# A change to a kernel

A Trainium2 kernel in raw Bass. Each change is traced through the code before it is run; then its result is given, and at the end why.

## The inputs

From the reference program:

~~~python
D_MODEL = 2048
BATCH = 1
SEQ = 256
DEPTH = 1
CHUNK = 64
HEAD_DIM = 128
SWA_Q_HEADS = 8
SWA_KV_HEADS = 2
WINDOW = 128
WINDOW_CHUNKS = WINDOW // CHUNK
SB_HEADS = 8
SB_BLOCK = 128
DN_HEADS = 8
DN_CONV = 4
SWA_Q_W = SWA_Q_HEADS * HEAD_DIM
SWA_KV_W = SWA_KV_HEADS * HEAD_DIM
SB_W = SB_HEADS * HEAD_DIM
DN_W = DN_HEADS * HEAD_DIM
IN_WIDTHS = (SWA_Q_W, SWA_KV_W, SWA_KV_W,
             SB_W, SB_W, SB_W,
             3 * DN_W, DN_HEADS, DN_HEADS, DN_W,
             D_MODEL, D_MODEL, D_MODEL)
N_IN = sum(IN_WIDTHS)
N_GROUPS = 4
EXPERTS_PER_GROUP = 8
N_EXPERTS = N_GROUPS * EXPERTS_PER_GROUP
TOP_K = 2
D_EXPERT = 512
MOE_BLOCK = 128
PLE_DIM = 256
kernel_name = "hybrid_swa_stickbreak_gdn_hiermoe"
~~~

The reference program's inputs, by name, type and shape:

~~~text
x: float32 [1, 256, 2048]
p: float32 [1, 1, 256, 256]
mix_norm: float32 [1, 2048]
w_in: float32 [1, 2048, 14864]
swa_q_norm: float32 [1, 128]
swa_k_norm: float32 [1, 128]
swa_sinks: float32 [1, 8]
sb_q_norm: float32 [1, 128]
sb_k_norm: float32 [1, 128]
dn_conv: float32 [1, 4, 3072]
dn_a_log: float32 [1, 8]
dn_dt_bias: float32 [1, 8]
dn_out_norm: float32 [1, 128]
w_branch_a: float32 [1, 1024, 2048]
w_branch_b: float32 [1, 1024, 2048]
w_branch_c: float32 [1, 1024, 2048]
w_out: float32 [1, 2048, 2048]
ffn_norm: float32 [1, 2048]
w_group: float32 [1, 2048, 4]
b_group: float32 [1, 4]
w_router: float32 [1, 2048, 32]
b_router: float32 [1, 32]
w_e_gate: float32 [1, 32, 2048, 512]
w_e_up: float32 [1, 32, 2048, 512]
w_e_down: float32 [1, 32, 512, 2048]
ple_norm: float32 [1, 2048]
w_ple_gate: float32 [1, 2048, 2048]
w_ple_proj: float32 [1, 256, 2048]
~~~

## The kernel

This version passes the check below. Parts that the changes do not touch are left out, as marked.

~~~python
import concourse.bass as bass
from concourse import mybir
from contextlib import ExitStack
F32 = mybir.dt.float32
F32R = mybir.dt.float32r
I32 = mybir.dt.int32
ALU = mybir.AluOpType
ACT = mybir.ActivationFunctionType
AX = mybir.AxisListType
ds = bass.ds
P = 128
D = 2048
KT = D // P
S = 256
TT = S // P
CH = 64
NCH = S // CH
NH = 8
SWQ, SWK, SWV = 0, 1024, 1280
SBQ, SBK, SBV = 1536, 2560, 3584
DNQ, DNK, DNV, DNAB, DNZ = 4608, 5632, 6656, 7680, 7696
GATE = 8720
N_IN = GATE + 3 * D
NE, NG, EPG = 32, 4, 8
DE = 512
WIN = 32
NSLOT = 2 * S
PLE = 256
HS = P ** -0.5
EPS = 1e-6
BIG = 1e30
F_NGC, F_BETA, F_BEG, F_KD, F_SINK, F_CONV = 0, 2, 4, 6, 8, 9
NF = 21
SMALL = 20
EXP_LN_SET = 6
PAIRS, PRO = 4, 4
NG_U, NU = 72, 88
def gate_units(i):
    return range(4) if i == 0 else range(6 * i - 2, 6 * i + 2)
def branch_units(i):
    return range(6 * i + 8, 6 * i + 10) if i < 11 else range(70, 72)
def out_units(n):
    return range(NG_U + 4 * n, NG_U + 4 * n + 4)
FIRST = 17
TRANSPOSE_AT = (26, 44, 62, 73)
PL_PIECE = (0, 1, 3, 4)
CHUNK_BANK = (0, 1, 2, 3, 4, 5, 0, 1)
ACC_BANK = (6, 4, 2, 0)
CHUNK_ORDER = (0, 1, 4, 5, 2, 3, 6, 7)
def hybrid_trunk(nc, x, p, mix_norm, w_in, swa_q_norm, swa_k_norm, swa_sinks, sb_q_norm, sb_k_norm, dn_conv,
                 dn_a_log, dn_dt_bias, dn_out_norm, w_branch_a, w_branch_b, w_branch_c, w_out, ffn_norm, w_group,
                 b_group, w_router, b_router, w_e_gate, w_e_up, w_e_down, ple_norm, w_ple_gate, w_ple_proj, out):
    ctx = ExitStack()
    with ctx:
        def sb(name, shape, dt=F32):
            return ctx.enter_context(nc.sbuf_tensor(name, shape, dt))
        sems = {}
        base = {name: (group, i) for group, names in (
            ("pool_step", ("iota", "ident", "consts")),
            ("pe_step", ("ksw_ss", "rows_bc", "abT", "vT", "ab_tok", "gc", "lT_mm", "logits", "pT_mm", "counts", "places", "slots")),
            ("act_step", ("x_rms0", "x_rms", "ksw_sq", "ksw_rt", "v_raw", "abT_sb", "vt_sw", "ab_sp", "gc_exp", "x1_rms", "gexps")),
            ("dve_step", ("eps", "rb", "kT_sw", "ab_v", "g", "gc_sb", "maxes", "chosen", "pT", "windows",
                          "jobs"))) for i, name in enumerate(names)}
        base.update(x3T_in=("xnT_in", 8))
        for b in range(PAIRS):
            base[f"ufull{b}"] = (f"full{b}", 16 * (1 + 2 * NH))
        base["u_hi"], base["u_lo"] = ("w_hi", PRO + 8 * NH), ("v_lo", 4 * NH + 2)
        for b in PL_PIECE:
            base[f"plfull{b}"] = (f"mfull{b}", 16 * (NE // 2 if b < 2 else NE))
        def sem(name):
            name = base.get(name, (name, 0))[0]
            if name not in sems:
                sems[name] = ctx.enter_context(nc.semaphore(name))
            return sems[name]
        def event(name, n):
            name, before = base.get(name, (name, 0))
            return sem(name), n + before
# ... lines 78 to 80 left out
        x_tok = sb("x_tok", [P, TT, D])
        xnT_at = -(-nc.sbuf_base // 32) * 32
        xnT = sb("xnT", [P, KT, S])
        mo_at = -(-nc.sbuf_base // 32) * 32
# ... lines 85 to 92 left out
        def tmp(n):
            for a in arenas:
                if a[1] + n <= a[2]:
                    a[1] += n
                    return a[0][:, a[1] - n:a[1]]
            raise MemoryError(n)
        cv, ex = tmp(768), tmp(768)
        sq_sb, r_sb, qk_sb, qk_dn, vt_sw, sq_dn, r_dn = (tmp(512) for _ in range(7))
        am, smx = tmp(384), tmp(384)
        r_sw = tmp(256)
        za, sp = tmp(384), tmp(384)
        sq_sw, q_sw, decT, attnT, vb = (tmp(256) for _ in range(5))
        pT = tmp(384)
        kbg, kdec, eG, nwT, state = (tmp(P) for _ in range(5))
        pm, n21 = (tmp(P).rearrange("p (t n) -> p t n", t=TT) for _ in range(2))
        yt = tmp(S).rearrange("p (a t n) -> p a t n", a=2, t=TT)
        ez, v_sw, vn, raw_z, raw_sw, raw_v, v_sb = (tmp(256) for _ in range(7))
        nT, inv = (tmp(S).rearrange("p (t n) -> p t n", t=TT) for _ in range(2))
        powT = tmp(S).rearrange("p (t a n) -> p t a n", t=TT, a=2)
        abw, abT = r_dn[:, 0:S], r_dn[:, S:2 * S]
        abw = abw.rearrange("p (t n) -> p t n", t=KT)
        v_sb = v_sb.rearrange("p (t n) -> p t n", t=TT)
        vt_sw = vt_sw.rearrange("p (g n) -> p g n", g=2)
        raw_sb = sb("raw_sb", [P, 2, S])
        raw_dn = sb("raw_dn", [P, 3, 3 + S])
        kT_sw = sb("kT_sw", [P, 2, S])
        hs = sb("hs", [P, F_CONV])
        hc = sb("hc", [P, NF - F_CONV])
        sm = sb("sm", [P, 16])
        head = sb("head", [P, NF, NH])
        gt = q_sw[:, 0:128].rearrange("p (i n) -> p i n", i=8)
        rows = sb("rows", [1, 64])
        rb = sb("rb", [P, 64])
        gains = sb("gains", [P, 8])
        ng, ngf, ngp, ngr = (sb(n, [P, KT]) for n in ("ng", "ngf", "ngp", "ngr"))
        rs2 = sb("rs2", [P, 8])
        convw = sb("convw", [P, 24, 4])
        epsb = sb("epsb", [P, 1])
        ident, ones, nones, negL, upper = (sb(n, [P, P]) for n in ("ident", "ones", "nones", "negL", "upper"))
        scan_masks = sb("scan_masks", [P, 4 * P])
        capdn, nmask, cumc, sufc = (scan_masks[:, P * i:P * i + P] for i in range(4))
        pin = scan_masks[:].rearrange("p (j n) -> p j n", j=2)
        capsb, masksw = sb("capsb", [P, 3, P]), sb("masksw", [P, 3, P])
        iota = sb("iota", [P, NSLOT + WIN])
        ioi = xnT[:, :, :].rearrange("p t s -> p (t s)")[:, 0:NSLOT + WIN].bitcast(I32)
        wr = sb("wr", [P, KT, NG + NE])
        lg = sb("lg", [P, TT, NG + NE])
        desc = sb("desc", [P, NG + NE])
# ... lines 141 to 164 left out
        assert xnT_at == x_tok_at + 4 * KT * S
        xhl = nc.alloc_sbuf_tensor_at("xhl", [P, 2, KT, S], F32R, offset=x_tok_at)
        xh, xl = xhl[:, 0], xhl[:, 1]
        wh = [nc.alloc_sbuf_tensor_at(f"wh{p}", [P, KT, P], F32R, offset=ring_at + 8192 * (PAIRS + p)) for p in range(PAIRS)]
        wl = [nc.alloc_sbuf_tensor_at(f"wl{p}", [P, KT, P], F32R, offset=ring_at + 8192 * p) for p in range(PAIRS)]
        x3h = nc.alloc_sbuf_tensor_at("x3h", [P, KT, S], F32R, offset=mo_at + 4 * 4096)
        x3l = nc.alloc_sbuf_tensor_at("x3l", [P, KT, S], F32R, offset=xnT_at)
        plh = [nc.alloc_sbuf_tensor_at(f"plh{i}", [P, 8, 512], F32R, offset=o) for i, o in enumerate((hp_at, ring_at + 16384 * 2))]
        pll = [nc.alloc_sbuf_tensor_at(f"pll{i}", [P, 8, 512], F32R, offset=ring_at + 16384 * PL_PIECE[i]) for i in range(4)]
        abh, abl = (nc.alloc_sbuf_tensor_at(n, [P, KT, 16], F32R, offset=mo_at + 4 * o) for n, o in (("abh", 8192), ("abl", 8448)))
        uh, ul = ([w[:].rearrange("p t n -> p (t n)").rearrange("p (k n) -> p k n", k=4) for w in ws] for ws in (wh, wl))
        oh = nc.alloc_sbuf_tensor_at("oh", [P, 3, NH, S], F32R, offset=ring_at + 4 * 16384)
        ol = nc.alloc_sbuf_tensor_at("ol", [P, 3, NH, S], F32R, offset=mo_at + 4 * 4096)
        mh = nc.alloc_sbuf_tensor_at("mh", [P, KT, S], F32R, offset=mo_at)
        ml = nc.alloc_sbuf_tensor_at("ml", [P, KT, S], F32R, offset=hp_at)
        esig = [ring[:, 22528 + 512 * t:23040 + 512 * t] for t in range(TT)]
        macc = [ring[:, 23552 + 512 * t:24064 + 512 * t] for t in range(TT)]
        m_flat = [ring[:, 4096 * i:4096 * i + 4096].rearrange("p (a n) -> p a n", a=1) for i in range(6)]
        m_flat += [xnT[:, :, :].rearrange("p t s -> p (t s)").rearrange("p (a n) -> p a n", a=1),
# ... lines 184 to 186 left out
        NPL = 8
# ... lines 188 to 191 left out
        bank = [ctx.enter_context(nc.psum_tensor(f"bank{i}", [P, 512], F32)) for i in range(8)]
        BLOCKS = (slice(0, CH), slice(CH, P))
# ... lines 194 to 199 left out
        w_in_v = w_in.rearrange("a (t p) n -> p (a t) n", p=P)
# ... lines 201 to 208 left out
        def tile_cols(s, h):
            return (DNQ, DNK, DNV, SBV, SBQ, SBK, DNZ, SWQ)[s] + h * P
        ctx.enter_context(nc.allow_non_contiguous_dma(reason="small parameters by partition"))
        block = ctx.enter_context(nc.Block())
        @block.sync
        def _(sp):
            for t in range(TT):
                sp.dma_start(x_tok[:, t, :], x.rearrange("a (t p) n -> p (a t) n", p=P)[:, t, :]).then_inc(sem(f"x_in{t}"), 16)
            sp.dma_start(ng[:], mix_norm.rearrange("a (t p) -> p (a t)", p=P)).then_inc(sem("ng_in"), 16)
            for s, c in enumerate((SWK, SWK + P, SWV, SWV + P)):
                sp.dma_start(slot[s], w_in_v[:, :, c:c + P]).then_inc(sem(f"full{s}"), 16)
            small = [(abw[:], w_in_v[:, :, DNAB:DNAB + 16]),
                     (rows[0:1, 0:8], dn_dt_bias), (rows[0:1, 8:16], dn_a_log), (rows[0:1, 16:24], swa_sinks),
                     (rows[0:1, 24:28], b_group), (rows[0:1, 28:60], b_router),
                     (gains[:, 0:1], swa_q_norm.rearrange("a p -> p a")),
                     (gains[:, 1:2], swa_k_norm.rearrange("a p -> p a")),
                     (gains[:, 2:3], sb_q_norm.rearrange("a p -> p a")),
                     (gains[:, 3:4], sb_k_norm.rearrange("a p -> p a")),
                     (gains[:, 4:5], dn_out_norm.rearrange("a p -> p a")),
                     (ngf[:], ffn_norm.rearrange("a (p t) -> p (a t)", p=P)),
                     (ngp[:], ple_norm.rearrange("a (t p) -> p (a t)", p=P)),
# ... lines 230 to 233 left out
            for i, (to, of) in enumerate(small):
                sp.dma_start(to, of).then_inc(sem("small_in"), 16)
            assert len(small) == SMALL
            for s in range(8):
                sp.wait_ge(*event("tile_mm", s + 1))
                sp.dma_start(slot[s % PAIRS], w_in_v[:, :, ds(tile_cols(s, 0), P)]).then_inc(sem(f"full{s % PAIRS}"), 16)
            with sp.Fori(1, NH) as h:
                for s in range(8):
# ... lines 242 to 262 left out
            def expert_piece(i, e, odd=0):
                if isinstance(e, int) and e == 0 and i < 2:
                    return sp.dma_start(m_flat[i], weu_v[:, ds(e, 1), i * 4096:i * 4096 + 4096])
                if isinstance(e, int) and e == 0 and i < 4:
                    return sp.dma_start(m_flat[i], weg_v[:, ds(e, 1), (i - 2) * 4096:(i - 2) * 4096 + 4096])
                if i < 2:
                    return sp.dma_start(m_flat[i + 6 * odd], weg_v[:, ds(e, 1), i * 4096:i * 4096 + 4096])
                if i < 4:
                    return sp.dma_start(m_flat[i], weu_v[:, ds(e, 1), (i - 2) * 4096:(i - 2) * 4096 + 4096])
                return sp.dma_start(m_down[i - 4], wed_v[:, ds(e, 1), 2 * (i - 4):2 * (i - 4) + 2, :])
            for u in range(NU):
                unit_load(u)
                if u == 74:
# ... lines 276 to 278 left out
                    sp.wait_ge(*event("unit_mm", gate_units(11)[3] + 1))
                    sp.dma_start(x_tok[:], x.rearrange("a (t p) n -> p (a t) n", p=P)).then_inc(sem("x_in"), 16)
                if u in (78, 80):
                    i = 4 + (u - 78) // 2
# ... lines 283 to 293 left out
            def blocks_before(e):
                return sp.value_load(jobs[0:1, 1, ds(e, 1)], min_val=1, max_val=64)
            def later_pieces(h, odd):
                e = 2 * h + odd
                if not (isinstance(h, int) and h == 0):
                    before = blocks_before(e - 1)
                    for i in range(2):
                        sp.wait_ge(*event(f"mused{i}", before))
                        expert_piece(i, e, odd).then_inc(sem(f"mfull{i + 6 * odd}"), 16)
                before = blocks_before(e)
                for i in range(2, 6):
                    sp.wait_ge(*event(f"mused{i}" if i < 5 else "y_mm", before))
                    expert_piece(i, e).then_inc(sem(f"mfull{i}"), 16)
# ... lines 307 to 320 left out
                for t in range(TT):
                    sp.wait_ge(*event("result", 2 * n + t + 1))
                    sp.dma_start(out_v[:, t, n * 512:n * 512 + 512], x_tok[:, t, n * 512:n * 512 + 512])\
                      .then_inc(sem("stored"), 16)
            sp.wait_ge(*event("stored", 16 * 8))
        @block.gpsimd
        def _(pool):
            sel_ = pool.affine_select
            pool.iota(ioi, pattern=[[1, NSLOT + WIN]], base=0, channel_multiplier=0)
            pool.memset(ident[:], 0.0)
            pool.memset(ones[:], 1.0)
            pool.memset(nones[:], -1.0)
            pool.memset(capsb[:], 0.0)
            pool.memset(capdn, 0.0)
            pool.memset(masksw[:], 0.0)
            pool.drain()
            pool.tensor_copy(iota[:], ioi).then_inc(sem("iota"), 1)
            sel_(out=ident[:], in_=ident[:], compare_op=ALU.not_equal, fill=1.0, base=0, pattern=[[-1, P]],
                 channel_multiplier=1).then_inc(sem("ident"), 1)
            sel_(out=negL[:], in_=nones[:], compare_op=ALU.is_ge, fill=0.0, base=0, pattern=[[-1, P]], channel_multiplier=1)
            sel_(out=upper[:], in_=ones[:], compare_op=ALU.is_gt, fill=0.0, base=0, pattern=[[1, P]], channel_multiplier=-1)
            for b in (0, 2):
                sel_(out=capsb[:, b, :], in_=capsb[:, b, :], compare_op=ALU.is_gt, fill=-BIG, base=0,
                     pattern=[[1, P]], channel_multiplier=-1)
            sel_(out=capdn, in_=capdn, compare_op=ALU.is_ge, fill=-BIG, base=0, pattern=[[1, P]], channel_multiplier=-1)
            sel_(out=nmask, in_=nones[:], compare_op=ALU.is_gt, fill=0.0, base=0, pattern=[[1, P]], channel_multiplier=-1)
            sel_(out=cumc, in_=ones[:], compare_op=ALU.is_ge, fill=0.0, base=0, pattern=[[1, P]], channel_multiplier=-1)
            sel_(out=sufc, in_=ones[:], compare_op=ALU.is_gt, fill=0.0, base=0, pattern=[[-1, P]], channel_multiplier=1)
            pool.drain()
            pool.memset(masksw[CH:P, 1, CH:P], -BIG)
            pool.drain()
            pool.memset(masksw[0:CH, 0, CH:P], -BIG)
            pool.memset(masksw[0:CH, 2, CH:P], -BIG)
            pool.drain()
            pool.memset(masksw[:, 1, 0:CH], -BIG)
            pool.tensor_scalar(desc[:, 0:NG], iota[:, 0:NG], -1.0, float(NG), ALU.mult, ALU.add)
            pool.tensor_scalar(desc[:, NG:NG + NE], iota[:, 0:NE], -1.0, float(NE), ALU.mult, ALU.add)
            pool.tensor_scalar(thr[:], iota[0:NE, 0:8], float(WIN), float(WIN), ALU.mult, ALU.add)
            pool.drain().then_inc(sem("consts"), 1)
            def lo(p, t):
                pool.wait_ge(*event("w_hi", t + 1))
                pool.tensor_tensor(wl[p][:], slot[p], wh[p][:], ALU.subtract).then_inc(sem("w_lo"), 1)
            for k in range(0, KT, 4):
                pool.wait_ge(*event("x_hi", k // 4 + 1))
                pool.tensor_tensor(xl[:, k:k + 4, 0:P], xnT[:, k:k + 4, 0:P], xh[:, k:k + 4, 0:P], ALU.subtract)\
                    .then_inc(sem("x_lo0"), 1)
            lo(1, 1)
            pool.wait_ge(*event("small_in", 16 * SMALL))
            pool.tensor_copy(abh[:], abw)
            pool.drain()
            pool.tensor_tensor(abl[:], abw, abh[:], ALU.subtract).then_inc(sem("ab_parts"), 1)
            def lo_pieces(p, t):
                pool.wait_ge(*event("w_hi", t + 1))
                for k in range(0, KT, 4):
                    i = pool.tensor_tensor(wl[p][:, k:k + 4, :], slot[p][:, k:k + 4, :], wh[p][:, k:k + 4, :], ALU.subtract)
                i.then_inc(sem("w_lo"), 1)
            for s in range(1, 8, 2):
                lo_pieces(s % PAIRS, s + PRO)
            with pool.Fori(1, NH) as h:
                for s in range(1, 8, 2):
                    lo_pieces(s % PAIRS, 8 * h + s + PRO)
            lo_pieces(1, 8 * NH + 1 + PRO)
            pool.wait_ge(*event("jobs", 1))
            pool.memset(swT, 0.0)
            pool.memset(ysb, 0.0)
            pool.drain().then_inc(sem("y"), 1)
        @block.tensor
        def _(pe):
            mm = pe.matmul
            pe.wait_ge(*event("ident", 1))
            def transposes(src, ready, evac, base):
                for i in range(8):
                    t, k = i // 4, 4 * (i % 4)
                    if i % 4 == 0:
                        pe.wait_ge(*event(ready, base // 4 + t + 1))
                    if i >= 4:
                        pe.wait_ge(*event(evac, base + i - 3))
                    for j in range(4):
                        m = pe.transpose(bank[2 + i % 4][:, j * P:j * P + P], src(t, k + j), ident[:])
                    m.then_inc(sem(evac + "_in"), 1)
# ... lines 401 to 418 left out
            for g in range(2):
                tile(bank[0][:, g * S:g * S + S], g, g, ("w_lo" if g else "v_lo", 1)).then_inc(sem("tile_mm"), 1)
            tile(bank[1][:, 0:S], 2, 2, ("v_lo", 2)).then_inc(sem("tile_mm"), 1)
            pe.wait_ge(*event("ksw_sq", 1))
            mm(bank[2][:], ones[:], sq_sb, start=True, stop=True).then_inc(sem("ksw_ss"), 1)
            tile(bank[1][:, S:2 * S], 3, 3, ("v_lo", 3)).then_inc(sem("tile_mm"), 1)
            pe.wait_ge(*event("small_in", 16 * SMALL))
            pe.wait_ge(*event("consts", 1))
            mm(bank[6][:, 0:60], ones[0:1, :], rows[0:1, 0:60], start=True, stop=True).then_inc(sem("rows_bc"), 1)
            pe.wait_ge(*event("ab_parts", 1))
            for i, (w_, x_) in enumerate(((abh, xh), (abh, xl), (abl, xh))):
                for k in range(KT):
                    m = mm(bank[7][0:16, 0:S], w_[:, k, :], x_[:, k, :], start=(i + k == 0), stop=(i == 2 and k == KT - 1))
            m.then_inc(sem("abT"), 1)
            pe.wait_ge(*event("v_raw", 1))
            for i in range(2 * TT):
                m = pe.transpose(bank[3][:, i * P:i * P + P], sq_dn[:, i * P:i * P + P], ident[:])
            m.then_inc(sem("vT"), 1)
            PIECES = ((0, 6), (6, 12), (12, 20), (20, 32))
            def wide(h, q, hold=None):
                s = q // 4
                p, to = s % PAIRS, bank[s % 2]
                if q % 4 == 0:
                    if not (isinstance(h, int) and 8 * h + s < 2):
                        pe.wait_ge(*event("raw", 8 * h + s - 1))
                    pe.wait_ge(*event("w_hi", 8 * h + s + PRO + 1))
                for i in range(*PIECES[q % 4]):
                    if i == KT:
                        pe.wait_ge(*(event("v_lo", 4 * h + s // 2 + 4) if s % 2 == 0 else event("w_lo", 4 * h + s // 2 + 2)))
                    if hold and i == PIECES[q % 4][1] - 1:
                        hold()
                    if i < KT:
                        m = mm(to[:].rearrange("p (a n) -> p a n", a=2), wh[p][:, i, :], xhl[:, :, i, :], start=(i == 0), stop=False,
                               skip_group_check=True)
                    else:
                        m = mm(to[:, 0:S], wl[p][:, i - KT, :], xh[:, i - KT, :], start=False, stop=(i == 2 * KT - 1),
                               skip_group_check=True)
                if q % 4 == 3:
                    m.then_inc(sem("tile_mm"), 1)
# ... lines 458 to 578 left out
                dense(30)
                dense(31)
                pe.wait_ge(*event("dn_osq", n))
                mm(bank[5][:, 0:S], ones[:], sq_dn[:, 0:S], start=True, stop=True).then_inc(sem("dn_oss"), 1)
            pe.wait_ge(*event("kT_sw", 1))
            wide(0, 0)
            pe.wait_ge(*event("abT_sb", 1))
            pe.wait_ge(*event("rb", 1))
            for t in range(TT):
                m = pe.transpose(bank[6][:, 64 + 16 * t:80 + 16 * t], abT[0:16, t * P:t * P + P], ident[0:16, 0:16])
            m.then_inc(sem("ab_tok"), 1)
            for q in range(1, 5):
                wide(0, q)
            pe.wait_ge(*event("g", 1))
            mm(bank[7][:, 0:16], cumc, gt[:, 4, :], start=True, stop=True)
            mm(bank[7][:, 16:32], sufc, gt[:, 4, :], start=True, stop=True).then_inc(sem("gc"), 1)
            for q in range(5, 32):
                wide(0, q)
                if q % 2 == 0 and q // 2 - 3 < 8:
# ... lines 598 to 603 left out
            with pe.Fori(1, NH) as h:
                mix(h - 1, h, lambda q, hold=None: wide(h, q, hold))
            def unit(u, to, hi, lo, k0, first, last, a=0, b=24, hold=None):
                p = u % PAIRS
                steps = [(x_, w_, t, k) for x_, w_ in ((hi, uh), (lo, uh), (hi, ul)) for t in range(TT) for k in range(4)]
# ... lines 609 to 623 left out
            def gate_unit(i, j, a=0, b=24, hold=None):
                unit(gate_units(i)[j], bank[2 * (i % 2):2 * (i % 2) + 2], lambda k, t: xh[:, k, tok(t)],
                     lambda k, t: xl[:, k, tok(t)], 4 * j, j == 0, j == 3, a, b, hold)
            def first_gates(q, hold=None):
                if q == 0:
                    pe.wait_ge(*event("raw", 8 * NH))
                if q == FIRST:
                    pe.wait_ge(*event("sb_out", NH))
                i, q0, n = (0, 0, FIRST) if q < FIRST else (1, FIRST, 32 - FIRST)
                at, end = 96 * (q - q0) // n, 96 * (q - q0 + 1) // n
                while at < end:
                    b = min(end, at // 24 * 24 + 24)
                    gate_unit(i, at // 24, at % 24, b - at // 24 * 24, hold if b == end else None)
                    at = b
            mix(NH - 1, NH, first_gates)
            def gate(i):
                if i >= 2:
                    pe.wait_ge(*event("gsig", 2 * i - 2))
                for j in range(4):
                    gate_unit(i, j)
            def branch(i):
                b = i % 3
                if i == 11:
                    pe.wait_ge(*event("mT_lo", 6))
                elif i >= 1:
                    pe.wait_ge(*event("prod", 2 * i))
                if i < 3:
                    pe.wait_ge(*event("o_hi", b + 1))
                    pe.wait_ge(*event("o_lo", b + 1))
                for j in range(2):
                    unit(branch_units(i)[j], bank[6:8] if i in (0, 11) else bank[4:6], lambda k, t: oh[:, b, k, tok(t)],
                         lambda k, t: ol[:, b, k, tok(t)], 4 * j, j == 0, j == 1)
            def merged_transposes(n):
                for t in range(TT):
                    pe.wait_ge(*event("merging", 6 * n + 5 + t))
                    if n:
                        pe.wait_ge(*event("mT_lo", 2 * n - 1 + t))
                    for j in range(4):
                        m = pe.transpose(bank[6 + t][:, j * P:j * P + P], macc[t][:, j * P:j * P + P], ident[:])
                    m.then_inc(sem("mT_in"), 1)
# ... lines 664 to 669 left out
            def x1_transposes(n):
                for t in range(TT):
                    pe.wait_ge(*event("x1", 2 * n + t + 1))
                    if n:
                        pe.wait_ge(*event("x1T", 2 * n - 1 + t))
                    for j in range(4):
                        m = pe.transpose(bank[4 + t][:, j * P:j * P + P], x_tok[:, t, (4 * n + j) * P:(4 * n + j) * P + P], ident[:])
                    m.then_inc(sem("x1T_in"), 1)
            def part_logits(n):
                pe.wait_ge(*event("x1T", 2 * n + 2))
                for k in range(4):
                    m = mm(bank[6][0:NG + NE, 0:S], wr[:, 4 * n + k, :], x1T[n % 2][:, k, :], start=(n + k == 0),
                           stop=(n == 2 and k == 3))
                if n == 2:
                    m.then_inc(sem("lT_mm"), 1)
                else:
                    m.then_inc(sem("lT_part"), 1)
# ... lines 687 to 716 left out
            O = rt[:, 6]
# ... lines 718 to 728 left out
            mm(bank[2][:, 32:64], nwb, upper[0:NE, 0:NE], start=True, stop=True)
            mm(bank[2][:, 64:96], nwb, ident[0:NE, 0:NE], start=True, stop=True).then_inc(sem("slots"), 1)
            def combine(v, t):
                if t == 0:
                    pe.wait_ge(*event("y", v))
                pe.wait_ge(*event("x2", 2 * v - 1 + t))
                for j in range(4):
                    m = mm(bank[4 + j][:], swT[32 * j:32 * j + 32, t, :], ysb[32 * j:32 * j + 32, :], start=True, stop=True)
                return m
            def window(v, gate_full, full, odd, first=False):
# ... lines 739 to 776 left out
                pe.wait_ge(*event("hidden", v + 1))
                pe.transpose(bank[2][:, S:S + P], hh, ident[:]).then_inc(sem("hT_mm"), 1)
                pe.wait_ge(*event("hidT", v))
                for i in range(2):
# ... lines 781 to 790 left out
            def expert(h, odd):
                e = 2 * h + odd
                gate_full, full = (h + 1) * 16, (e + 1) * 16
                first = isinstance(h, int) and e == 0
                w0 = 0 if first else pe.value_load(jobs[0:1, 1, ds(e, 1)], min_val=0, max_val=64)
                more = pe.value_load(jobs[0:1, 0, ds(e, 1)], min_val=0, max_val=7)
                with pe.Fori(0, more + 1) as w:
                    window(w0 + w + 1, gate_full, full, odd, first)
            def ple_part(n):
                for t in range(TT):
                    for j in range(2):
                        m = mm(bank[t][:], kT_sw[:, j, t * P:t * P + P], wpp[:, j, ds(n * 512, 512)],
                               start=(j == 0), stop=(j == 1))
                m.then_inc(sem("pple_mm"), 1)
# ... lines 805 to 820 left out
            def last_rows(i):
                t, j = i // 4, i % 4
                if i >= 6:
                    pe.wait_ge(*event("x3_lo", i - 5))
                mm(bank[CHUNK_BANK[i]][:], swT[32 * j:32 * j + 32, t, :], ysb[32 * j:32 * j + 32, :], start=True, stop=True)\
                    .then_inc(sem("last_mm"), 1)
            def chunk_T(i):
                t, j = i // 4, i % 4
                pe.wait_ge(*event("x2_last", i + 1))
                for k in range(4):
                    m = pe.transpose(bank[CHUNK_BANK[i]][:, k * P:k * P + P],
                                     x_tok[:, t, (4 * j + k) * P:(4 * j + k) * P + P], ident[:])
                m.then_inc(sem("x3T_in"), 1)
            def ple_mm(u, t, product, ks=range(8), first=False, last=False):
                x_, w_ = ((x3h, plh[u % 2]), (x3l, plh[u % 2]), (x3h, pll[u % 4]))[product]
                for k in ks:
                    m = mm(bank[ACC_BANK[u // 2] + t][:], x_[:, 8 * (u % 2) + k, t * P:t * P + P], w_[:, k, :],
                           start=(first and k == 0), stop=(last and k == 7))
                return m
# ... lines 840 to 881 left out
        def bc(ap, shape):
            return ap.to_broadcast(shape)
        @block.scalar
        def _(act):
            def f(out, in_, func, **kw):
                return act.activation(out, in_, func, **kw)
            def load_exp_ln():
                act.add_instruction(mybir.InstLoadActFuncSet(act_func_set_id=EXP_LN_SET, name=nc.get_next_instruction_name(),
                                                             engine=mybir.EngineType.Activation))
            def inverse_root(to, of, scale):
                f(to, of, ACT.Ln, scale=scale, bias=epsb[:, 0:1])
                act.drain()
                return f(to, to, ACT.Exp, scale=-0.5)
# ... lines 895 to 901 left out
            def hi(h, s):
                p, before = s % PAIRS, 0 if isinstance(h, int) and h < 0 else 1 + 2 * h + s // PAIRS
                act.wait_ge(*event(f"full{p}", 16 * (before + 1)))
                f(wh[p][:], slot[p], ACT.Copy).then_inc(sem("w_hi"), 1)
            def x_hi(t):
                for k in range(0, KT, 4):
                    act.wait_ge(*event("xnT", 4 * t + k // 4 + 1))
                    f(xh[:, k:k + 4, t * P:t * P + P], xnT[:, k:k + 4, t * P:t * P + P], ACT.Copy).then_inc(sem("x_hi"), 1)
            x_hi(0)
            hi(-1, 0)
# ... lines 912 to 914 left out
            hi(-1, 3)
            act.wait_ge(*event("tile_mm", 2))
            f(sq_sb, bank[0][:], ACT.Square).then_inc(sem("ksw_sq"), 1)
            act.wait_ge(*event("ksw_ss", 1))
            inverse_root(r_sb, bank[2][:], 1.0 / P).then_inc(sem("ksw_rt"), 1)
            act.wait_ge(*event("tile_mm", 4))
            f(sq_dn, bank[1][:], ACT.Copy).then_inc(sem("v_raw"), 1)
            hi(0, 0)
            act.wait_ge(*event("abT", 1))
            f(abT[0:16, :], bank[7][0:16, 0:S], ACT.Copy).then_inc(sem("abT_sb"), 1)
            act.wait_ge(*event("vT", 1))
            f(vt_sw, bank[3][:].rearrange("p (g n) -> p g n", g=2), ACT.Copy).then_inc(sem("vt_sw"), 1)
            hi(0, 1)
            act.wait_ge(*event("ab_v", 1))
            f(gt[:, 1, :], gt[:, 0, :], ACT.Abs)
            f(gt[:, 3, 0:8], rb[:, 8:16], ACT.Exp)
            f(gt[:, 5, :].rearrange("p (t h) -> p t h", t=TT), ab_psum[:, :, 8:16], ACT.Exp, scale=-1.0)
            act.drain()
            f(gt[:, 1, :], gt[:, 1, :], ACT.Exp, scale=-1.0)
# ... lines 934 to 939 left out
            def decay_rows(i):
                act.wait_ge(*event("diag_mm", i + 1))
                t, hq = i // 4, (i // 2) % 2
                f(Gb[:, 4 * hq:4 * hq + 4, t * P:t * P + P], bank[4][:].rearrange("p (h n) -> p h n", h=4), ACT.Copy)
                act.drain().then_inc(sem("Gb"), 1)
            def mix(n, evac, hi, sigmoid_conv):
                act.drain()
# ... lines 947 to 957 left out
                act.wait_ge(*event("dn_ss", n))
                inverse_root(r_dn, bank[5][:], 1.0).then_inc(sem("dn_rt"), 1)
                hi(2)
                act.wait_ge(*event("sw_ss", n))
                inverse_root(r_sw, bank[5][:, 0:S], 1.0 / P).then_inc(sem("sw_rt"), 1)
                act.wait_ge(*event("sb_vT", n))
                f(v_sb, bank[2][:, 0:S].rearrange("p (t n) -> p t n", t=TT), ACT.Copy).then_inc(sem("sb_v"), 1)
                hi(3)
                evac(1)
# ... lines 967 to 991 left out
                f(pm[BLOCKS[0], :, :], nT_psum[BLOCKS[0], :, 0:CH], ACT.Copy)
                f(pm[BLOCKS[1], :, :], nT_psum[BLOCKS[1], :, CH:P], ACT.Copy).then_inc(sem("dn_roundp"), 1)
                f(n21[BLOCKS[1], :, :], nT_psum[BLOCKS[1], :, 0:CH], ACT.Copy).then_inc(sem("dn_n21"), 1)
                act.wait_ge(*event("sw_prT", n))
                f(pT, bank[4][:, 0:384], ACT.Copy).then_inc(sem("sw_pT"), 1)
                hi(5)
                for r in range(5):
                    act.wait_ge(*event("dn_sqr", 6 * n - 5 + r))
                    f(pm, pm_psum, ACT.Copy).then_inc(sem("dn_roundp"), 1)
                    if r == 0:
                        act.wait_ge(*event("sw_av", n))
# ... lines 1003 to 1014 left out
                act.wait_ge(*event("dn_y", n))
                f(yt[0:CH, :, :, :], yt_psum, ACT.Copy).then_inc(sem("dn_yt"), 1)
                evac(4)
                act.wait_ge(*event("dn_w", n))
                f(nwT, bank[7][:, 0:P], ACT.Copy, scale=-1.0).then_inc(sem("dn_nw"), 1)
                hi(7)
                evac(5)
# ... lines 1022 to 1028 left out
                act.wait_ge(*event("dn_oss", n))
                inverse_root(r_dn[:, 0:S], bank[5][:, 0:S], 1.0 / P).then_inc(sem("dn_ort"), 1)
            def conv_sig(n):
                act.wait_ge(*event("dn_conv", n))
                f(ex, cv, ACT.Sigmoid).then_inc(sem("dn_sig"), 1)
# ... lines 1034 to 1041 left out
            def unit_hi(u):
                act.wait_ge(*event(f"ufull{u % PAIRS}", 16 * (u // PAIRS + 1)))
                f(uh[u % PAIRS], unit_slot[u % PAIRS], ACT.Copy).then_inc(sem("u_hi"), 1)
            def sig(i):
                act.wait_ge(*event("unit_mm", gate_units(i)[3] + 1))
                if i:
                    act.wait_ge(*event("merging", 2 * i))
                for t in range(TT):
                    f(esig[t], bank[2 * (i % 2) + t][:], ACT.Sigmoid).then_inc(sem("gsig"), 1)
            def merged_hi(n):
                for t in range(TT):
                    act.wait_ge(*event("mT_in", 2 * n + t + 1))
                    f(mh[:, 4 * n:4 * n + 4, t * P:t * P + P], bank[6 + t][:].rearrange("p (k n) -> p k n", k=4), ACT.Copy)\
                        .then_inc(sem("mT_hi"), 1)
            def x1_squares(n):
                for t in range(TT):
                    act.wait_ge(*event("x1", 2 * n + t + 1))
                    f(ysb, x_tok[:, t, n * 512:n * 512 + 512], ACT.Square,
                      accum_out=sm[:, 4 * t + n:4 * t + n + 1])
                    act.drain()
            def o_hi(b):
                f(oh[:, b, :, :], outs[:, b, :, :], ACT.Copy).then_inc(sem("o_hi"), 1)
            mix(NH, lambda s: o_hi(s - 4) if s in (4, 5) else None, unit_hi, lambda: sig(0))
            unit_hi(10)
# ... lines 1066 to 1078 left out
            act.wait_ge(*event("lT_mm", 1))
            f(lT, bank[6][0:NG + NE, 0:S], ACT.Copy).then_inc(sem("lT"), 1)
            x1_squares(3)
            for t in range(TT):
# ... lines 1083 to 1091 left out
            for t in range(TT):
                f(lg[:, t, 0:NG], lg[:, t, 0:NG], ACT.Exp, bias=rsm[:, 6, t:t + 1], accum_out=rsm[:, 9, t:t + 1])
            act.drain().then_inc(sem("gexps"), 1)
            def window(v):
                act.wait_ge(*event("gate_mm", v))
                f(eg, bank[0][:, 0:P], ACT.Sigmoid).then_inc(sem("gate_sig"), 1)
                act.wait_ge(*event("swT_mm", v))
                f(swT, bank[2][:, 0:S].rearrange("p (t n) -> p t n", t=TT), ACT.Copy).then_inc(sem("swT"), 1)
                act.wait_ge(*event("hT_mm", v))
                f(hT, bank[2][:, S:S + P], ACT.Copy).then_inc(sem("hidT"), 1)
                act.wait_ge(*event("y_mm", v))
                f(ysb, bank[3][:], ACT.Copy).then_inc(sem("y"), 1)
            act.wait_ge(*event("jobs", 1))
            with act.Fori(0, NE) as e:
# ... lines 1106 to 1109 left out
            def chunk_hi(i):
                t, j = i // 4, i % 4
                act.wait_ge(*event("x3T_in", i + 1))
                f(x3h[:, 4 * j:4 * j + 4, t * P:t * P + P], bank[CHUNK_BANK[i]][:].rearrange("p (k n) -> p k n", k=4), ACT.Copy)\
                    .then_inc(sem("x3_hi"), 1)
            def ple_hi(q):
                u, half = q // 2, q % 2
                if half == 0:
                    act.wait_ge(*event(f"plfull{PL_PIECE[u % 4]}", 16 * (u // 4 + 1)))
                    if u >= 2:
                        act.wait_ge(*event("plh_used", u - 1))
                        act.wait_ge(*event("p_lo", u - 1))
                for k in range(4 * half, 4 * half + 4):
                    i = f(plh[u % 2][:, k, :], pl_slot[u % 4][:, k, :], ACT.Copy,
                          scale=ngp[:, 8 * (u % 2) + k:8 * (u % 2) + k + 1])
                i.then_inc(sem("p_hi"), 1)
# ... lines 1126 to 1151 left out
                for q in range(4 * n + 8, min(4 * n + 12, 2 * NPL)):
                    ple_hi(q)
        @block.vector
        def _(dve):
            tt, ts, stt = dve.tensor_tensor, dve.tensor_scalar, dve.scalar_tensor_tensor
            def nxt():
                dve.drain()
            dve.memset(epsb[:], EPS).then_inc(sem("eps"), 1)
            dve.memset(raw_dn[:, :, 0:3], 0.0)
            dve.wait_ge(*event("iota", 1))
            def x_norm(t):
                dve.wait_ge(*event("x_rms" if t else "x_rms0", 1))
                ts(x_n[:, t, :], x_tok[:, t, :], rs2[:, 4 + t:5 + t], None, ALU.mult).then_inc(sem("x_n"), 1)
            x_norm(0)
            dve.wait_ge(*event("ng_in", 16))
            for i in range(8):
                t, k = i // 4, 4 * (i % 4)
                if i == 2:
                    x_norm(1)
                dve.wait_ge(*event("xnT_in", i + 1))
                tt(xnT[:, k:k + 4, t * P:t * P + P], bank[2 + i % 4][:].rearrange("p (k n) -> p k n", k=4),
                   bc(ng[:, k:k + 4].unsqueeze(2), [P, 4, P]), ALU.mult).then_inc(sem("xnT"), 1)
            for k in range(0, KT, 4):
                dve.wait_ge(*event("x_hi", 5 + k // 4))
                tt(xl[:, k:k + 4, P:S], xnT[:, k:k + 4, P:S], xh[:, k:k + 4, P:S], ALU.subtract).then_inc(sem("x_lo1"), 1)
            def lo(p, t):
                dve.wait_ge(*event("w_hi", t + 1))
                tt(wl[p][:], slot[p], wh[p][:], ALU.subtract).then_inc(sem("v_lo"), 1)
            lo(0, 0)
            lo(2, 2)
            lo(3, 3)
            dve.wait_ge(*event("small_in", 16 * SMALL))
            for part in range(3):
                c = F_CONV + 4 * part
# ... lines 1186 to 1212 left out
            def add_halves(s, h):
                to = (raw_dn[:, 0, 3:], raw_dn[:, 1, 3:], raw_dn[:, 2, 3:], raw_v, raw_sb[:, 0, :], raw_sb[:, 1, :],
                      raw_z, raw_sw)[s]
                dve.wait_ge(*event("tile_mm", 8 * h + s + PRO + 1))
                dve.tensor_reduce(to, bank[s % 2][:].rearrange("p (a n) -> p n a", a=2), AX.X, ALU.add).then_inc(sem("raw"), 1)
            def diag(i):
                t, hq, kind = i // 4, (i // 2) % 2, i % 2
                src = g_(6) if kind == 0 else head[:, F_BETA:F_BETA + 2, :]
                tt((cv, ex)[i % 2][:, 0:512].rearrange("p (h n) -> p h n", h=4),
                   bc(ident[:].unsqueeze(1), [P, 4, P]), bc(src[:, t, 4 * hq:4 * hq + 4].unsqueeze(2), [P, 4, P]),
                   ALU.mult).then_inc(sem("diag"), 1)
            def neg_beta(i):
                t, hq = i // 4, (i // 2) % 2
                tt(nBb[:, 4 * hq:4 * hq + 4, t * P:t * P + P], bank[5][:].rearrange("p (h n) -> p h n", h=4),
                   bc(nmask.unsqueeze(1), [P, 4, P]), ALU.mult).then_inc(sem("diag_bc"), 1)
# ... lines 1228 to 1247 left out
            dve.wait_ge(*event("vt_sw", 1))
            dve.drain().then_inc(sem("head"), 1)
            def tap(j, n):
                if j == 0:
# ... lines 1252 to 1262 left out
            def silu(n):
                dve.wait_ge(*event("dn_sig", n))
                tt(cv, cv, ex, ALU.mult).then_inc(sem("dn_silu"), 1)
            def mix(n, next_tap, next_silu, lo, evac):
# ... lines 1267 to 1276 left out
                stt(qk_dn[:, 0:S], cv[:, 0:S], HS, r_dn[:, 0:S], ALU.mult, ALU.mult)
                tt(qk_dn[:, S:2 * S], cv[:, S:2 * S], r_dn[:, S:2 * S], ALU.mult).then_inc(sem("dn_qk"), 1)
                G = Gb[:, one, :].rearrange("p a s -> p (a s)")
                for t in range(TT):
# ... lines 1281 to 1285 left out
                dve.wait_ge(*event("sw_rt", n))
                stt(q_sw, raw_sw, gains[:, 6:7], r_sw, ALU.mult, ALU.mult).then_inc(sem("sw_q"), 1)
                dve.wait_ge(*event("sb_ln", n))
                stt(sp, bank[3][:, 0:384], 0.0, za, ALU.max, ALU.add)
# ... lines 1290 to 1379 left out
            def unit_lo(u):
                dve.wait_ge(*event("u_hi", u + 1))
                tt(ul[u % PAIRS], unit_slot[u % PAIRS], uh[u % PAIRS], ALU.subtract).then_inc(sem("u_lo"), 1)
            def o_lo(b):
                dve.wait_ge(*event("o_hi", b + 1))
                tt(ol[:, b, :, :], outs[:, b, :, :], oh[:, b, :, :], ALU.subtract).then_inc(sem("o_lo"), 1)
            mix(NH, lambda j: None, lambda: o_lo(0), lambda s: (unit_lo(s), o_lo(1) if s == 8 else None), lambda s: None)
            def prod(i):
# ... lines 1388 to 1400 left out
            def merged_lo(n):
                for t in range(TT):
                    dve.wait_ge(*event("mT_hi", 2 * n + t + 1))
                    tt(ml[:, 4 * n:4 * n + 4, t * P:t * P + P], bank[6 + t][:].rearrange("p (k n) -> p k n", k=4),
                       mh[:, 4 * n:4 * n + 4, t * P:t * P + P], ALU.subtract).then_inc(sem("mT_lo"), 1)
            def x1_add(n):
                dve.wait_ge(*event("unit_mm", out_units(n)[3] + 1))
                dve.wait_ge(*event("x_in", 16))
                for t in range(TT):
                    o = x_tok[:, t, n * 512:n * 512 + 512]
                    tt(o, o, bank[2 * (n % 2) + t][:], ALU.add).then_inc(sem("x1"), 1)
            def x1_evac(n):
                for t in range(TT):
                    dve.wait_ge(*event("x1T_in", 2 * n + t + 1))
                    if n == 2:
                        dve.wait_ge(*event("lT_part", 1))
                    if n == 3:
                        dve.wait_ge(*event("lT_part", 2))
                    tt(x1T[n % 2][:, :, t * P:t * P + P], bank[4 + t][:].rearrange("p (k n) -> p k n", k=4),
                       bc(ngr[:, 4 * n:4 * n + 4].unsqueeze(2), [P, 4, P]), ALU.mult).then_inc(sem("x1T"), 1)
# ... lines 1421 to 1438 left out
            R = lambda i: rsm[:, i, :]
# ... lines 1440 to 1468 left out
            def first_max(m, first, one_hot, scratch):
                dve.tensor_reduce(R(m), el, AX.X, ALU.max)
                nxt()
                tt(scratch, el, b8(m, NE), ALU.is_equal)
                nxt()
                tt(scratch, scratch, bc(desc[:, NG:].unsqueeze(1), [P, TT, NE]), ALU.mult)
                nxt()
                dve.tensor_reduce(R(first), scratch, AX.X, ALU.max)
                nxt()
                tt(one_hot, bc(desc[:, NG:].unsqueeze(1), [P, TT, NE]), b8(first, NE), ALU.is_equal)
                nxt()
# ... lines 1480 to 1483 left out
            first_max(4, 5, oh2, rt[:, 5])
            tt(R(7), R(4), R(2), ALU.subtract).then_inc(sem("maxes"), 1)
            O = rt[:, 6]
            tt(O, oh1, oh2, ALU.add).then_inc(sem("chosen"), 1)
# ... lines 1488 to 1513 left out
            nxt()
            ts(posw[:, 0:2, :], rt[:, 9], 1.0, None, ALU.subtract).then_inc(sem("hidden"), 1)
            dve.wait_ge(*event("slots", 1))
            dve.tensor_copy(jobs[0:1, 2, :], bank[2][0:1, 0:32])
            dve.tensor_copy(jobs[0:1, 1, :], bank[2][0:1, 32:64])
            ts(jobs[0:1, 0, :], bank[2][0:1, 64:96], 1.0, None, ALU.subtract).then_inc(sem("jobs"), 1)
            dve.engine_nop().then_inc(sem("x2"), 1)
            nxt()
            def projected(n):
                dve.wait_ge(*event("pple_mm", n + 1))
                for t in range(TT):
                    dve.tensor_copy(pple[:, t, ds(n * 512, 512)], bank[t][:])
            def add(v, t):
                dve.wait_ge(*event("c_mm", 2 * v - 1 + t))
                for j in range(4):
                    o = x_tok[:, t, j * 512:j * 512 + 512]
                    i = tt(o, o, bank[4 + j][:], ALU.add)
                i.then_inc(sem("x2"), 1)
# ... lines 1532 to 1574 left out
            def chunk_add(i):
                t, j = i // 4, i % 4
                o = x_tok[:, t, j * 512:j * 512 + 512]
                dve.wait_ge(*event("last_mm", i + 1))
                tt(o, o, bank[CHUNK_BANK[i]][:], ALU.add).then_inc(sem("x2_last"), 1)
            def chunk_lo(i):
                t, j = i // 4, i % 4
                hi = x3h[:, 4 * j:4 * j + 4, t * P:t * P + P]
                dve.wait_ge(*event("x3_hi", CHUNK_ORDER.index(i) + 1))
                tt(x3l[:, 4 * j:4 * j + 4, t * P:t * P + P], bank[CHUNK_BANK[i]][:].rearrange("p (k n) -> p k n", k=4), hi,
                   ALU.subtract).then_inc(sem("x3_lo"), 1)
            def ple_lo(u):
                for k in range(8):
                    if k % 4 == 0:
                        dve.wait_ge(*event("p_hi", 2 * u + k // 4 + 1))
                    i = stt(pll[u % 4][:, k, :], pl_slot[u % 4][:, k, :], ngp[:, 8 * (u % 2) + k:8 * (u % 2) + k + 1],
                            plh[u % 2][:, k, :], ALU.mult, ALU.subtract)
                i.then_inc(sem("p_lo"), 1)
# ... lines 1593 to 1600 left out
            def result(n):
                for t in range(TT):
                    c = slice(n * 512, n * 512 + 512)
                    dve.wait_ge(*event("ple_sig", 2 * n + t + 1))
                    tt(pe_e[t], pe_e[t], pple[:, t, c], ALU.mult)
                    nxt()
                    tt(x_tok[:, t, c], x_tok[:, t, c], pe_e[t], ALU.add).then_inc(sem("result"), 1)
            for u in range(4):
                ple_lo(u)
# ... lines 1610 to 1614 left out
_INS = ["x", "p", "mix_norm", "w_in", "swa_q_norm", "swa_k_norm", "swa_sinks", "sb_q_norm", "sb_k_norm", "dn_conv",
# ... lines 1616 to 1618 left out
def kernel(**inputs):
# ... lines 1620 to 1624 left out
    for name in _INS:
        a = _np.ascontiguousarray(inputs[name])
        arrays[f"in_{name}"] = a
        args.append(nc.dram_tensor(f"in_{name}", a.shape, mybir.dt.from_np(a.dtype), kind="ExternalInput").ap())
    args.append(nc.dram_tensor("out_0", (1, S, D), F32, kind="ExternalOutput").ap())
# ... lines 1630 to 1633 left out
~~~

## The check

Each version is built for the chip and then run in the instruction-level simulator with its race detector on. The run must end, and the outputs must be finite and agree with the reference within bounds. A version can fail by a data race, a semaphore race, a deadlock, NaN or inf, wrong values, a read of memory that it has not written, or a refusal by the build. The simulator fills memory that was never written with NaN and refuses most reads of bytes that still belong to an earlier tile.

## Change 1, to the kernel above

~~~diff
--- before.py
+++ after.py
@@ -56,7 +56,7 @@
             return ctx.enter_context(nc.sbuf_tensor(name, shape, dt))
         sems = {}
         base = {name: (group, i) for group, names in (
-            ("pool_step", ("iota", "ident", "consts")),
+            ("pool_step", ("ab_zero", "iota", "ident", "consts")),
             ("pe_step", ("ksw_ss", "rows_bc", "abT", "vT", "ab_tok", "gc", "lT_mm", "logits", "pT_mm", "counts", "places", "slots")),
             ("act_step", ("x_rms0", "x_rms", "ksw_sq", "ksw_rt", "v_raw", "abT_sb", "vt_sw", "ab_sp", "gc_exp", "x1_rms", "gexps")),
             ("dve_step", ("eps", "rb", "kT_sw", "ab_v", "g", "gc_sb", "maxes", "chosen", "pT", "windows",
@@ -109,8 +109,7 @@
         ez, v_sw, vn, raw_z, raw_sw, raw_v, v_sb = (tmp(256) for _ in range(7))
         nT, inv = (tmp(S).rearrange("p (t n) -> p t n", t=TT) for _ in range(2))
         powT = tmp(S).rearrange("p (t a n) -> p t a n", t=TT, a=2)
-        abw, abT = r_dn[:, 0:S], r_dn[:, S:2 * S]
-        abw = abw.rearrange("p (t n) -> p t n", t=KT)
+        abw, abT = r_dn.rearrange("p (t n) -> p t n", t=KT), r_sw
         v_sb = v_sb.rearrange("p (t n) -> p t n", t=TT)
         vt_sw = vt_sw.rearrange("p (g n) -> p g n", g=2)
         raw_sb = sb("raw_sb", [P, 2, S])
@@ -128,6 +127,7 @@
         rs2 = sb("rs2", [P, 8])
         convw = sb("convw", [P, 24, 4])
         epsb = sb("epsb", [P, 1])
+        ab_sel = sb("ab_sel", [P, 16])
         ident, ones, nones, negL, upper = (sb(n, [P, P]) for n in ("ident", "ones", "nones", "negL", "upper"))
         scan_masks = sb("scan_masks", [P, 4 * P])
         capdn, nmask, cumc, sufc = (scan_masks[:, P * i:P * i + P] for i in range(4))
@@ -171,7 +171,7 @@
         x3l = nc.alloc_sbuf_tensor_at("x3l", [P, KT, S], F32R, offset=xnT_at)
         plh = [nc.alloc_sbuf_tensor_at(f"plh{i}", [P, 8, 512], F32R, offset=o) for i, o in enumerate((hp_at, ring_at + 16384 * 2))]
         pll = [nc.alloc_sbuf_tensor_at(f"pll{i}", [P, 8, 512], F32R, offset=ring_at + 16384 * PL_PIECE[i]) for i in range(4)]
-        abh, abl = (nc.alloc_sbuf_tensor_at(n, [P, KT, 16], F32R, offset=mo_at + 4 * o) for n, o in (("abh", 8192), ("abl", 8448)))
+        x_parts = (x_tok[:].rearrange("p t n -> p (t n)").rearrange("p (k s) -> p k s", k=KT), xnT)
         uh, ul = ([w[:].rearrange("p t n -> p (t n)").rearrange("p (k n) -> p k n", k=4) for w in ws] for ws in (wh, wl))
         oh = nc.alloc_sbuf_tensor_at("oh", [P, 3, NH, S], F32R, offset=ring_at + 4 * 16384)
         ol = nc.alloc_sbuf_tensor_at("ol", [P, 3, NH, S], F32R, offset=mo_at + 4 * 4096)
@@ -217,7 +217,8 @@
             sp.dma_start(ng[:], mix_norm.rearrange("a (t p) -> p (a t)", p=P)).then_inc(sem("ng_in"), 16)
             for s, c in enumerate((SWK, SWK + P, SWV, SWV + P)):
                 sp.dma_start(slot[s], w_in_v[:, :, c:c + P]).then_inc(sem(f"full{s}"), 16)
-            small = [(abw[:], w_in_v[:, :, DNAB:DNAB + 16]),
+            sp.wait_ge(*event("ab_zero", 1))
+            small = [(abw[:, :, 0:16], w_in_v[:, :, DNAB:DNAB + 16]),
                      (rows[0:1, 0:8], dn_dt_bias), (rows[0:1, 8:16], dn_a_log), (rows[0:1, 16:24], swa_sinks),
                      (rows[0:1, 24:28], b_group), (rows[0:1, 28:60], b_router),
                      (gains[:, 0:1], swa_q_norm.rearrange("a p -> p a")),
@@ -327,6 +328,7 @@
         def _(pool):
             sel_ = pool.affine_select
             pool.iota(ioi, pattern=[[1, NSLOT + WIN]], base=0, channel_multiplier=0)
+            pool.memset(r_dn, 0.0).then_inc(sem("ab_zero"), 1)
             pool.memset(ident[:], 0.0)
             pool.memset(ones[:], 1.0)
             pool.memset(nones[:], -1.0)
@@ -365,10 +367,6 @@
                 pool.tensor_tensor(xl[:, k:k + 4, 0:P], xnT[:, k:k + 4, 0:P], xh[:, k:k + 4, 0:P], ALU.subtract)\
                     .then_inc(sem("x_lo0"), 1)
             lo(1, 1)
-            pool.wait_ge(*event("small_in", 16 * SMALL))
-            pool.tensor_copy(abh[:], abw)
-            pool.drain()
-            pool.tensor_tensor(abl[:], abw, abh[:], ALU.subtract).then_inc(sem("ab_parts"), 1)
             def lo_pieces(p, t):
                 pool.wait_ge(*event("w_hi", t + 1))
                 for k in range(0, KT, 4):
@@ -425,10 +423,11 @@
             pe.wait_ge(*event("small_in", 16 * SMALL))
             pe.wait_ge(*event("consts", 1))
             mm(bank[6][:, 0:60], ones[0:1, :], rows[0:1, 0:60], start=True, stop=True).then_inc(sem("rows_bc"), 1)
-            pe.wait_ge(*event("ab_parts", 1))
-            for i, (w_, x_) in enumerate(((abh, xh), (abh, xl), (abl, xh))):
-                for k in range(KT):
-                    m = mm(bank[7][0:16, 0:S], w_[:, k, :], x_[:, k, :], start=(i + k == 0), stop=(i == 2 and k == KT - 1))
+            for k0 in range(0, KT, 4):
+                for i, x_ in enumerate(x_parts):
+                    for j in range(4):
+                        m = mm(bank[7][32 * j:32 * j + 32, 0:S], abw[:, k0 + j, :], x_[:, k0 + j, :], start=(k0 + i == 0),
+                               stop=(k0 == KT - 4 and i == 1))
             m.then_inc(sem("abT"), 1)
             pe.wait_ge(*event("v_raw", 1))
             for i in range(2 * TT):
@@ -585,7 +584,7 @@
             pe.wait_ge(*event("abT_sb", 1))
             pe.wait_ge(*event("rb", 1))
             for t in range(TT):
-                m = pe.transpose(bank[6][:, 64 + 16 * t:80 + 16 * t], abT[0:16, t * P:t * P + P], ident[0:16, 0:16])
+                m = mm(bank[6][:, 64 + 16 * t:80 + 16 * t], abT[:, t * P:t * P + P], ab_sel[:], start=True, stop=True)
             m.then_inc(sem("ab_tok"), 1)
             for q in range(1, 5):
                 wide(0, q)
@@ -921,7 +920,7 @@
             f(sq_dn, bank[1][:], ACT.Copy).then_inc(sem("v_raw"), 1)
             hi(0, 0)
             act.wait_ge(*event("abT", 1))
-            f(abT[0:16, :], bank[7][0:16, 0:S], ACT.Copy).then_inc(sem("abT_sb"), 1)
+            f(abT, bank[7][:, 0:S], ACT.Copy).then_inc(sem("abT_sb"), 1)
             act.wait_ge(*event("vT", 1))
             f(vt_sw, bank[3][:].rearrange("p (g n) -> p g n", g=2), ACT.Copy).then_inc(sem("vt_sw"), 1)
             hi(0, 1)
@@ -1158,7 +1157,12 @@
                 dve.drain()
             dve.memset(epsb[:], EPS).then_inc(sem("eps"), 1)
             dve.memset(raw_dn[:, :, 0:3], 0.0)
-            dve.wait_ge(*event("iota", 1))
+            dve.wait_ge(*event("ident", 1))
+            dve.tensor_tensor(ab_sel[:], ident[:, 0:16], ident[:, 32:48], ALU.add)
+            dve.drain()
+            dve.tensor_tensor(ab_sel[:], ab_sel[:], ident[:, 64:80], ALU.add)
+            dve.drain()
+            dve.tensor_tensor(ab_sel[:], ab_sel[:], ident[:, 96:112], ALU.add)
             def x_norm(t):
                 dve.wait_ge(*event("x_rms" if t else "x_rms0", 1))
                 ts(x_n[:, t, :], x_tok[:, t, :], rs2[:, 4 + t:5 + t], None, ALU.mult).then_inc(sem("x_n"), 1)
~~~

### Trace

1. The hunks, in order.
- `pool_step` gains "ab_zero" in front: offsets become ab_zero 0, iota 1, ident 2, consts 3.
- `abw` becomes all of `r_dn` as [P, 16, 32]; `abT` becomes `r_sw` [P, 256].
- New tensor `ab_sel` [P, 16].
- `abh`, `abl` are removed; `x_parts` is a view of `x_tok` as [P, 16, 256] and `xnT`, both F32.
- SP waits on ab_zero, then loads into `abw[:, :, 0:16]`.
- Pool memsets `r_dn` and increments ab_zero.
- Pool loses the `small_in` wait, the hi/lo split of `abw` and the `ab_parts` increment.
- PE loses the `ab_parts` wait; the matmuls go to `bank[7][32*j:32*j+32, 0:S]`.
- The transpose into `bank[6]` becomes a matmul of `abT` with `ab_sel`.
- ACT copies all 128 partitions of `bank[7][:, 0:S]` into `abT`.
- DVE waits on ident instead of iota and builds `ab_sel` with three adds.

2. Counts on `pool_step`. Pool increments in program order: memset `r_dn` (1), `tensor_copy(iota...)` (2), the `ident` select (3), the last drain (4). `event("ab_zero",1)` is 1, ident is 3, consts is 4, so every target is reached. Can value 1 come from another increment? The `pool.drain()` after the memsets stands between the first increment and the second, so 1 means the memset finished. Iota and ident stay neighbours. The DVE wait rises from iota to value 3, which needs the memset, iota and ident increments all, since the consts increment sits behind two more drains. No ambiguity arises.

3. Deadlock through the new SP wait? The memset is the second Pool instruction and has no wait in front of it. SP passes at once.

4. `abw`. 512 columns over t=16 gives 32 per k. The memset zeroes all, SP waits for it, and the DMA fills columns 0:16 of each k. PE reads after `pe.wait_ge(*event("small_in", 16 * SMALL))`, value 320, with `len(small)` still 20. The zero columns 16:32 are ordered by ab_zero → SP → DMA → small_in, and also by the consts wait. The later writer `inverse_root(r_dn, ...)` in ACT's `mix` follows ACT's `abT` wait and `act.drain()`. The read is covered.

5. The removed Pool block. Pool afterwards runs `lo_pieces` (slot, wh, wl, behind `w_hi`) and the memsets behind `jobs`; none reads a small parameter. `ab_parts` has no other printed user. Did `ab_parts` order PE after the writers of xh and xl? It came after Pool's `x_lo0` work, but not after DVE's `x_lo1` work. The `tile(...)` calls before it must already wait for x_lo0 and x_lo1; `tile` is left out, so that is not checked line by line. Printed lines give part of it: PE waited on `("v_lo", 3)`, which DVE increments after its x_lo1 subtractions, and `("w_lo", 1)` follows Pool's x_lo0 subtractions in queue order.

6. What do `x_parts` hold? `xhl` is placed at `x_tok_at` with shape [P, 2, 16, 256]. `x_tok` is 2×2048 = 4096 floats, which equals KT×S, and `assert xnT_at == x_tok_at + 4 * KT * S` puts `xl` on `xnT`. So `x_parts[0][:, k, :]` is the bytes of `xh[:, k, :]` and `x_parts[1]` those of `xl`. By value the product is W·xh + W·xl with W in full F32, the intended projection. Both operands are F32, as in `mm(bank[2][:], ones[:], sq_sb, ...)`.

7. Who wrote these bytes under the names read? `x_tok` was written by the DMA and `xnT` by the DVE `tt`, so neither is unwritten. Both were later overwritten under the name `xhl`. Does the simulator refuse a read under the older name? Its refusal concerns bytes that still belong to an earlier tile. Here every byte has been written. The printed DVE loop shows the pattern inside one tensor: at k=0 `tt(xl[:, 0:4, P:S], xnT[...])` writes part of `xnT` under `xhl`, and at k=4 it reads other bytes of `xnT`. That shows mixed ownership is tolerated, but not a read of the very bytes rewritten under `xhl`. The new matmul does exactly that: the last writer of each byte is `f(xh[...])` or `tt(xl[...])`, and nothing writes under `x_tok` again until `sp.dma_start(x_tok[:], ...)` at u == 74. In the code before the change, reads of these bytes after the split use `xh`, `xl`, `xhl`. The read under `x_tok` therefore meets bytes that hold another tensor's data, one of the listed failures. It happens on every schedule, at k0=0, i=0, j=0.

8. Accumulation in `bank[7]`. Trip k0=0, i=0: j=0..3 each have `start=True`, on partitions 0:32, 32:64, 64:96, 96:128. The Trainium skill, PSUM — Partial Sum Buffer, states that the first-matmul flag clears bits only in the quadrants written, and groups in different quadrants are independent. Trip k0=4, i=1 adds k=4+j onto quadrant j. Last trip k0=12, i=1 has `stop=True` for each j. Quadrant j ends with the sum over k = j, 4+j, 8+j, 12+j. All four share row tile 0 and are column tiles at 0, 32, 64, 96, positions that the Trainium skill, TensorE: Matmul & The Clock Gate, lists as legal. These matmuls lack `skip_group_check=True`; the four groups lie on disjoint partitions, and what is checked there is not printed. All 128 partitions × 256 columns get written, so the ACT copy reads no NaN.

9. `ab_sel`. Column c is 1 at partitions c, 32+c, 64+c, 96+c. The matmul gives out[tok, c] = sum of the four partials, shape [128, 16], at columns 64:80 and 80:96. `start=True` clears bits only; `rb` was already waited on. The third add has no drain or increment. Is it ordered before PE's read? PE waits on `rb` and `kT_sw`, which DVE increments later on its in-order queue. The neighbour `x_norm(0)` does not touch `ab_sel`. The drains close the two same-engine reads.

10. `abT` on `r_sw`. ACT writes it after `abT`; PE reads after `abT_sb`. The next writer, `inverse_root(r_sw, ...)`, waits on `sw_ss`, which PE issues after `ab_tok`. No other printed access falls between.

11. Weighing. Semaphores, shapes, accumulation and values close. The open item is step 7: the projection reads `x_tok` and `xnT` where `xhl` was the last writer. It is met on every schedule, but whether the simulator refuses a read under the older name is not fully settled by the printed lines. A refusal of the interleaved groups is possible, but nothing printed forces it. The forecast is a refused read of another tensor's data.

Verdict before the run: it reads memory that it has not written, or goes out of bounds (chance of passing: 42 in 100).

### Result

The version read memory that it had not written, or went out of bounds.

~~~text
RuntimeError: Attempt to read data for sbuf tensor x_tok (id: 7) accessed memory that's potentially conflicting with
  - xhl_49 (line 166, 
~~~

## Trying a fix

Step 7 found this: the refused `x_tok` (id 7) is the first half of `x_parts`, and the conflicting `xhl_49`, line 166, is `xhl`. The message is cut there; `xnT` has the same slip. Both parts need F32 views of `xhl` itself.

~~~diff
--- before.py
+++ after.py
@@ -172,5 +172,5 @@
         plh = [nc.alloc_sbuf_tensor_at(f"plh{i}", [P, 8, 512], F32R, offset=o) for i, o in enumerate((hp_at, ring_at + 16384 * 2))]
         pll = [nc.alloc_sbuf_tensor_at(f"pll{i}", [P, 8, 512], F32R, offset=ring_at + 16384 * PL_PIECE[i]) for i in range(4)]
-        x_parts = (x_tok[:].rearrange("p t n -> p (t n)").rearrange("p (k s) -> p k s", k=KT), xnT)
+        x_parts = (xh.bitcast(F32), xl.bitcast(F32))
         uh, ul = ([w[:].rearrange("p t n -> p (t n)").rearrange("p (k n) -> p k n", k=4) for w in ws] for ws in (wh, wl))
         oh = nc.alloc_sbuf_tensor_at("oh", [P, 3, NH, S], F32R, offset=ring_at + 4 * 16384)
~~~

`xh` and `xl` are slices of `xhl`, so the reads name the bytes' last writer, while `bitcast(F32)` keeps both operands F32 and the shapes [P, KT, S]. No count or space total moves. Risks left are a refusal of the four interleaved groups in `bank[7]`, or an overlap of the wider `r_dn` or `r_sw` use in the left-out arenas. Neither is forced by a printed line, so passing is likelier than not. Chance of passing: 77 in 100.

The patched version passed the check.

The run confirms that reads through views of `xhl` are accepted; the patched version was not run on a chip. Addresses, dtype and waits equal the failing version's, so the patch only quiets the check and gives nothing up. Whether the read under `xnT` alone would be refused was not run. The forecast's overlap in the left-out arenas was a guess, and nothing in the run bears it out.

## Why change 1 failed

As the message and the passing patch show, the simulator refuses this read, which names one tensor while its bytes were last written under another. Before the change these matmuls read `xh` and `xl` under the name that wrote them, and `sp.dma_start(x_tok[:], ...)` rewrote `x_tok` under its own name before `x1_add` read it.

The trace in hindsight. The forecast was right. Step 7 decided it, on the placement worked out in step 6. One count is off: step 2 puts the consts increment behind two more drains, while the printed Pool code has three plain drains between the `ident` select and the drain that carries it; the conclusion of step 2 stands. Step 7 names only `f(xh[...])` and `tt(xl[...])` as last writers; columns 0:P of `xl` were last written by `pool.tensor_tensor(xl[:, k:k + 4, 0:P], ...)`, also under `xhl`, so its conclusion stands. The result settles the doubt of step 11: the read under the older name is refused. The patched version keeps the four groups in `bank[7]` without `skip_group_check=True` and passed, so the check accepts them, which closes the doubt of step 8. Step 5 rested on the left-out `tile` for the order after the `xl` writes, and step 9 on the left-out `rb` and `kT_sw` increments; the patched version has the same waits and ran without a race in the simulator.

To carry over. When a change reads SBUF bytes that `alloc_sbuf_tensor_at` shares between tensors, find the name under which those bytes were last written and check that the read uses it. A read in another dtype can go through a `bitcast` of that tensor.
